# A change to a kernel

A Trainium2 kernel in raw Bass. Each change is traced through the code before it is run; then its result is given, and at the end why.

## The inputs

From the reference program:

~~~python
D_MODEL = 1024
BATCH = 1
SEQ = 512
DEPTH = 1
MEM_LEN = 256
CONV_CH = D_MODEL
CONV_K = 31
DIFF_HEADS = D_MODEL // 128
DIFF_HEAD_DIM = 64
DIFF_V_DIM = 2 * DIFF_HEAD_DIM
DIFF_WIDTH = DIFF_HEADS * DIFF_V_DIM
X_HEADS = 4
X_HEAD_DIM = D_MODEL // X_HEADS
X_WIDTH = X_HEADS * X_HEAD_DIM
N_BRANCH = 3
Q_BLOCK = 128
IN_SIZES = (
    2 * CONV_CH,
    CONV_CH,
    DIFF_WIDTH,
    DIFF_WIDTH,
    DIFF_WIDTH,
    DIFF_WIDTH,
    X_WIDTH,
    X_WIDTH,
    N_BRANCH * D_MODEL,
)
IN_COLS = sum(IN_SIZES)
IN_SPLITS = tuple(int(c) for c in np.cumsum(IN_SIZES)[:-1])
MIX_A = D_MODEL // 2
MIX_B = D_MODEL - MIX_A
CHUNK = 128
A_GROUPS = 4
A_GROUP_DIM = MIX_A // A_GROUPS
B_HEAD_DIM = 64
B_HEADS = MIX_B // B_HEAD_DIM
LORA_W = 64
LORA_A = 64
LORA_G = 160
RWKV_COLS = 3 * MIX_B + LORA_W + LORA_A + LORA_G
IN_COLS_2 = 2 * MIX_A + RWKV_COLS
FFN_HIDDEN = ((8 * D_MODEL + 3 * 256 - 1) // (3 * 256)) * 256
ALPHA = (2 * DEPTH) ** 0.25
LN_EPS = 1e-5
def setup_inputs(seed=0):
    out = dict(first_inputs(seed))
    for name, value in second_inputs(seed + 1).items():
        if name != "x":
            out[name + "_2"] = value
    return out
def setup_inputs(seed=0):
    import zlib
    import numpy as np
    out = dict(_drawn_inputs(seed))
    spreads = {}
    factors = {'mem_norm_g': 8.0,
     'conv_dw_b': 7.106,
     'conv_ln_g': 5.176,
     'conv_ln_b': 31.511,
     'diff_qn_g': 4.538,
     'diff_kn_g': 4.833,
     'lambda_q1': 3.237,
     'lambda_q2': 200.0,
     'diff_subln_g': 4.407,
     'x_qn_g': 8.0,
     'x_kn_g': 8.0,
     'emb_ln_b_2': 2.793,
     'b_ada_2': 4.839,
     'sg_ln_g_2': 29.589,
     'sg_ln_b_2': 64.0,
     'b_s_2': 7.138,
     'w_up_2': 8.0,
     'a0_2': 8.0,
     'a_up_2': 3.065,
     'k_k_2': 182.474,
     'k_a_2': 8.0,
     'r_k_2': 3.428,
     'lnx_g_2': 28.423,
     'lnx_b_2': 64.0,
     'ln1_b_2': 2.82,
     'ln2_b_2': 2.905}
    for name, (base, spread) in spreads.items():
        noise = np.random.default_rng([zlib.crc32(name.encode()), seed]).standard_normal(out[name].shape)
        drawn = base * np.exp(spread * noise) if base else spread * noise
        out[name] = __import__('jax').numpy.asarray(drawn.astype(out[name].dtype))
    for name, factor in factors.items():
        out[name] = (out[name] * factor).astype(out[name].dtype)
    return out
~~~

## The kernel

This version passes the check below. Parts that the changes do not touch are left out, as marked.

~~~python
import math
import numpy as np
import concourse.bass as bass
from concourse import mybir
FP32 = mybir.dt.float32
FP32R = mybir.dt.float32r
ACT = mybir.ActivationFunctionType
ALU = mybir.AluOpType
AX = mybir.AxisListType.X
P = 128
D = 1024
S = 512
M = 256
KT = D // P
TT = S // P
MT = M // P
CONV_K = 31
PAD = CONV_K - 1
HEADS = 8
HALF = 64
X_HEADS = 4
X_DIM = D // X_HEADS
# ... lines 23 to 34 left out
RAW, SPLIT = 4, 3
# ... lines 36 to 61 left out
        for pair in range(KT // 2):
# ... lines 63 to 81 left out
    for half in range(2):
# ... lines 83 to 102 left out
    for half in range(2):
# ... lines 104 to 109 left out
    for half in range(2):
# ... lines 111 to 125 left out
    def up(self, *key):
        self.count += self.step
        if self.counting:
            assert key not in self.value, key
            self.value[key] = self.count
        assert self.value[key] == self.count, key
        return self.sem, self.step
    def at(self, *key):
        return self.sem, self.value.get(key, 1) if self.counting else self.value[key]
# ... lines 135 to 139 left out
    def up(self):
        self.count += 1
        return self.sem, 1
# ... lines 143 to 149 left out
    def take(self, engine, signal, *key):
        if self.free is not None:
            engine.wait_ge(*self.free[0].at(*self.free[1]))
        self.free = (signal, key)
        return self.ap
# ... lines 155 to 157 left out
    def take(self, engine, use, signal, *key):
        place = self.places[self.uses % len(self.places)]
        self.uses += 1
        assert self.of.get(use, place.ap) is place.ap, use
        self.of[use] = place.ap
        return place.take(engine, signal, *key)
# ... lines 164 to 174 left out
        self.nc, self.at, self.end = nc, at, end
# ... lines 176 to 184 left out
def view(t):
    return t.bitcast(FP32)
# ... lines 187 to 192 left out
def build(nc, dram, out):
# ... lines 194 to 199 left out
    def signal(name, step=1):
        signals.append(Signal(nc.alloc_semaphore(name), step))
        return signals[-1]
# ... lines 203 to 205 left out
    def ring(aps):
        rings.append(Ring([Place(ap) for ap in aps]))
        return rings[-1]
# ... lines 209 to 233 left out
    conv = here("conv_out", [P, KT, S])
# ... lines 235 to 242 left out
    u_pad = [here(f"conv_in{n}", [P, PAD + S]) for n in range(2)]
# ... lines 244 to 250 left out
    v_x = here.pair("v_x", [P, MT, D])
# ... lines 252 to 313 left out
    hidden += [here.pair(f"hidden{n}", [P, S]) for n in range(19, FT)]
    ln_rows += [here(f"ln_rows{n}", [P, S]) for n in range(2, 4)]
    banks = [nc.alloc_psum_tensor(f"bank{n}", [P, 512], FP32) for n in range(8)]
    bank_places = [Place(bank[:, :]) for bank in banks]
    def bank_ring(numbers):
# ... lines 319 to 324 stand in the diff
    def place_ring(numbers, extra=()):
        rings.append(Ring([places[n] for n in numbers] + [Place(t[:, :]) for t in extra]))
        return rings[-1]
    conv_gate_ring, sq_ring, conv_r_ring = place_ring((0, 1)), place_ring((2, 3, 4)), place_ring((5,))
    silu_ring, norm_ring, norm_ring_q = place_ring((6, 7, 10)), place_ring((8, 9, 0, 1)), place_ring((8, 9))
# ... lines 330 to 340 left out
    def column(name, n=0):
        at = COLUMN_AT[name] + n
        return columns[:, at:at + 1]
# ... lines 344 to 361 left out
    def cut(n, size=P):
        return slice(n * size, (n + 1) * size)
# ... lines 364 to 370 left out
    dve_own = chain("dve_own")
# ... lines 372 to 376 left out
    taken = {"act": signal("taken_act"), "dve": signal("taken_dve")}
    x_loaded = [signal(f"x{t}_loaded", 16) for t in range(TT)]
    mem_loaded = [signal(f"mem{t}_loaded", 16) for t in range(MT)]
    again_loaded = [signal(f"x_again{t}_loaded", 16) for t in range(TT)]
    c_loaded, lam_loaded = signal("c_loaded", 16), signal("lam_loaded", 16)
    ws_loaded, lora_loaded = signal("ws_loaded", 16), signal("lora_loaded", 16)
    rows_loaded = signal("rows_loaded", 16)
    stored = signal("out_stored", 16)
# ... lines 385 to 391 stand in the diff
    y_added, y_hi, y_lo = signal("y_added"), signal("y_hi"), signal("y_lo")
    norm_sq, norm_sum, norm_r = signal("norm_sq"), signal("norm_sum"), signal("norm_r")
    norm_hi, norm_lo = signal("norm_hi"), signal("norm_lo")
    v_hi, v_lo = signal("v_hi"), signal("v_lo")
# ... lines 396 to 416 left out
    def start_pass():
        progress.update(hi=0, lo=0)
# ... lines 419 to 423 left out
    def activate(act, o, i, func, bias=0.0, scale=1.0, accum=None):
        if func in (ACT.Exp, ACT.Ln) and table[0] != LN_EXP:
            act.preload_act_table_set(LN_EXP)
            table[0] = LN_EXP
        elif func not in (ACT.Exp, ACT.Ln, ACT.Copy, ACT.Square, ACT.Identity):
            table[0] = func
        if accum is None:
            return act.activation(o, i, func, bias=bias, scale=scale)
        return act.activation(o, i, func, bias=bias, scale=scale, accum_out=accum)
# ... lines 433 to 437 left out
    def feed_hi(act, count=1):
        for _ in range(count):
# ... lines 440 to 447 left out
            act.activation(parts[n % SPLIT][0][:, :], raw[u % RAW][:, :], ACT.Copy).then_inc(*weight_hi.up(u))
    def lo_ready(u):
        return weight_lo_pool.at(u) if u in by_pool else weight_lo.at(u)
    def split_lo(engine, u, ready):
        hi, lo = parts[turn_of[u] % SPLIT]
        engine.wait_ge(*weight_hi.at(u))
        engine.tensor_tensor(lo[:, :], raw[u % RAW][:, :], view(hi[:, :]), ALU.subtract).then_inc(*ready.up(u))
# ... lines 455 to 485 left out
    def pool_program(pool):
# ... lines 487 to 493 left out
        for n in range(2):
            pool.memset(u_pad[n][:, 0:PAD], 0.0).then_inc(*pool_own.up())
# ... lines 496 to 501 left out
        for t in range(MT):
            pool.dma_start(mem_in[t][:, :], dram["mem"][cut(t), :]).then_inc(*mem_loaded[t].up())
# ... lines 504 to 533 left out
        for half in range(2):
# ... lines 535 to 583 left out
    def feature_unit(pe, label, bank, rhs, width=S, mid=None):
        u = index[label]
        hi, lo = parts[turn_of[u] % SPLIT]
        pe.wait_ge(*lo_ready(u))
        for k in range(KT):
            done = mm3(pe, bank[:, 0:width], (hi[:, cut(k)], lo[:, cut(k)]), (rhs[0][:, k, 0:width], rhs[1][:, k, 0:width]),
# ... lines 590 to 593 left out
    def token_unit(pe, label, pair, out_banks, lhs):
        u = index[(*label, pair)]
        hi, lo = parts[turn_of[u] % SPLIT]
        tiles, last = TILES[label[0]], pair == KT // 2 - 1
        pe.wait_ge(*lo_ready(u))
        for t in range(tiles):
            for j in range(2):
                k = 2 * pair + j
                done = mm3(pe, out_banks[t], (lhs[0][:, k, cut(t)], lhs[1][:, k, cut(t)]),
                           (hi[:, cut(j, 512)], lo[:, cut(j, 512)]), k == 0, k == KT - 1)
            if last:
                done.then_inc(*product.up(*label, "tile", t))
        if not last:
            done.then_inc(*product.up(*label, pair))
    def unit_bank(pe, label):
        return units.take(pe, label, taken[TAKEN_BY[label[0]]], *label)
# ... lines 610 to 617 stand in the diff
            done = pe.transpose(bank[:, cut(t)], tiles[t][:, cut(k)], ident[:, :])
        done.then_inc(*turned.up(what, k))
    def pe_program(pe):
        pe.wait_ge(*consts.at())
        pe_turn_rows(pe, "x", x_in, TT)
        pe.wait_ge(*turned_lo.at("x", KT - 1))
        for n in range(KT):
            feature_unit(pe, ("conv_b", n), unit_bank(pe, ("conv_b", n)), h_T)
            feature_unit(pe, ("conv_a", n), unit_bank(pe, ("conv_a", n)), h_T)
            feature_unit(pe, ("conv_gate", n), unit_bank(pe, ("conv_gate", n)), h_T)
            if n in (2, 3):
                for k in range(4 * (n - 2), 4 * (n - 1)):
                    pe_turn_rows_at(pe, "mem", mem_in, MT, k)
            feature_unit(pe, ("merge", 0, n), unit_bank(pe, ("merge", 0, n)), h_T)
            if n:
                pe_conv_mean(pe, n - 1)
        pe_keys(pe)
        pe.wait_ge(*branch_lo.at("conv", KT - 1))
        for d in range(KT):
# ... lines 637 to 644 left out
    def pe_conv_mean(pe, n):
        bank = stats.take(pe, "mean", conv_centred, KT - 1) if n == 0 else stats["mean"]
        pe.wait_ge(*conv_done.at(n))
        done = pe.matmul(bank, ones_all[:, :], conv[:, n, :], start=n == 0, stop=n == KT - 1)
        if n == KT - 1:
            done.then_inc(*conv_mean.up())
    def pe_conv_squares(pe, n):
        bank = stats.take(pe, "conv_sq", conv_r) if n == 0 else stats["conv_sq"]
        pe.wait_ge(*conv_sq.at(n))
# ... lines 654 to 667 stand in the diff
                pe_conv_mean(pe, KT - 1)
            if 3 <= i < 7:
                pe_conv_squares(pe, 2 * (i - 3))
                pe_conv_squares(pe, 2 * (i - 3) + 1)
            if i == 5:
                key_sum(1)
        for half in range(2):
            out_banks = [units.take(pe, ("xv", half, t), v_lo, "x", half, t) for t in range(MT)]
            for pair in range(KT // 2):
                token_unit(pe, ("xv", half), pair, out_banks, mem_T)
                if half == 0 and pair in (0, 2):
                    key_sum(2 + pair // 2)
    def pe_cross_scores(pe, h, t):
        bank = side.take(pe, ("xs", h, t), expd, "x", h, t)
        if t == 0:
            pe.wait_ge(*norm_lo.at("xq", h, 1))
        for c in range(2):
            done = mm3(pe, bank[:, 0:M], (q_x[h % 2][0][:, c, cut(t)], q_x[h % 2][1][:, c, cut(t)]),
                       (k_x[0][:, 2 * h + c, :], k_x[1][:, 2 * h + c, :]), c == 0, c == 1)
        done.then_inc(*score.up("x", h, t))
    def pe_cross_turn(pe, h, t):
        bank = side.take(pe, ("xt", h, t), p_lo, "x", h, t)
        pe.wait_ge(*mixed.at("x", h, t))
        for j in range(MT):
            done = pe.transpose(bank[:, cut(j)], p_ring["x", h, t][:, cut(j)], ident[:, :])
        done.then_inc(*p_turned.up("x", h, t))
    def pe_cross_value(pe, h, c):
        bank = side.take(pe, ("xo", h, c), o_gated, "x", h, c)
# ... lines 696 to 698 left out
        for j in range(MT):
            done = mm3(pe, bank, (v_x[0][:, j, cols], v_x[1][:, j, cols]), (p_T[0][:, j, :], p_T[1][:, j, :]), j == 0,
                       j == MT - 1)
        done.then_inc(*value.up("x", h, c))
    def pe_cross(pe):
# ... lines 704 to 709 left out
        def query_sum():
            bank = stats.take(pe, ("xq", h), norm_r, "xq", h)
            for c in range(2):
                pe.wait_ge(*norm_sq.at("xq", h, c))
# ... lines 714 to 717 left out
        pe.wait_ge(*norm_lo.at("xk", X_HEADS - 1, 1))
        pe.wait_ge(*v_lo.at("x", 1, MT - 1))
# ... lines 720 to 763 left out
        bank = side.take(pe, ("dt", h, t), p_lo, "d", h, t)
# ... lines 765 to 768 left out
    def pe_diff_value(pe, h):
        bank = side.take(pe, ("do", h), o_normed, h)
        pe.wait_ge(*p_lo.at("d", h, TT - 1))
        if h % 4 == 0:
            pe.wait_ge(*v_lo.at("d", h // 4, TT - 1))
# ... lines 774 to 778 left out
        bank = stats.take(pe, ("do", h), o_r, h)
        pe.wait_ge(*o_sq.at(h))
        pe.matmul(bank, ones_all[:, :], o_ring[h], start=True, stop=True).then_inc(*o_sum.up(h))
    def pe_qk_sum(pe, what, h):
        bank = stats.take(pe, (what, h), norm_r, what, h)
        pe.wait_ge(*norm_sq.at(what, h))
        pe.matmul(bank, ones_head[:, :], norm_ring_d[what, h], start=True, stop=True).then_inc(*norm_sum.up(what, h))
    def pe_differential(pe):
# ... lines 787 to 806 left out
        for h in range(HEADS):
# ... lines 808 to 812 left out
            if h in DV_AT:
                half = DV_AT[h]
                out_banks = [side.take(pe, ("dv", half, t), v_lo, "d", half, t) for t in range(TT)]
# ... lines 816 to 840 left out
    def pe_first_out(pe):
        pe.wait_ge(*y_lo.at(KT - 1))
        for half in range(2):
            places = side if half == 0 else half_places
            out_banks = [places.take(pe, ("w_out", half, t), row_ready, "x1", t, half) for t in range(TT)]
            for pair in range(KT // 2):
                token_unit(pe, ("w_out", half), pair, out_banks, h_T)
    def pe_second_in(pe):
        pe_turn_rows(pe, "emb", x_rows, TT)
        pe.wait_ge(*turned_lo.at("emb", KT - 1))
        for n in range(4):
            feature_unit(pe, ("pu", n), unit_bank(pe, ("pu", n)), h2_T)
        out_banks = [side.take(pe, ("pv", t), sg_gelu, t) for t in range(TT)]
        for pair in range(KT // 2):
# ... lines 855 to 869 left out
        bank = wide.take(pe, ("w", f), act_f, f, "log_w")
        pe.matmul(bank, lora_w[0:HALF, cols], lora_in[0:HALF, :], start=True, stop=True).then_inc(*pe_f.up(f, "w"))
        bank = wide.take(pe, ("a", f), act_f, f, "a")
        pe.matmul(bank, lora_w[HALF:P, cols], lora_in[HALF:P, :], start=True, stop=True).then_inc(*pe_f.up(f, "a"))
        yield
        bank = stats.take(pe, ("kk", f), dve_f, f, "clamped")
# ... lines 876 to 880 left out
        bank = stats.take(pe, ("bonus", f), dve_f, f, "bonus")
# ... lines 882 to 911 left out
        bank = wide.take(pe, ("NT", f, half), dve_c, f, half, "N")
# ... lines 913 to 938 left out
        bank = wide.take(pe, ("LkV", f, half), act_c, f, half, "LkV")
# ... lines 940 to 944 left out
        bank = wide.take(pe, ("GH", f, half), act_c, f, half, "GH")
# ... lines 946 to 982 left out
        bank = wide.take(pe, ("later", f), dve_s, f, "later")
# ... lines 984 to 988 left out
        bank = wide.take(pe, ("mean", f), dve_s, f, "centred")
# ... lines 990 to 992 left out
        bank = wide.take(pe, ("var", f), act_s, f, "r")
# ... lines 994 to 996 left out
        bank = wide.take(pe, ("gate", f), dve_s, f, "y")
# ... lines 998 to 1018 left out
        for half in range(2):
# ... lines 1020 to 1022 left out
    def pe_second_out(pe):
# ... lines 1024 to 1026 left out
        for half in range(2):
            places = side if half == 0 else half_places
            out_banks = [places.take(pe, ("w_out_2", half, t), moved, "mix", t, half) for t in range(TT)]
            for pair in range(KT // 2):
                token_unit(pe, ("w_out_2", half), pair, out_banks, (Mix(0), Mix(1)))
    def pe_ffn(pe):
        pe_turn_rows(pe, "ln1", x_rows, TT)
        pe.wait_ge(*turned_lo.at("ln1", KT - 1))
# ... lines 1035 to 1038 left out
        out_banks = {(t, half): last_places.take(pe, ("ffn", t, half), moved, "ffn", t, half)
                     for t in range(TT) for half in range(2)}
        for n in range(FT):
            u = index["ffn_out", n]
            hi, lo = parts[turn_of[u] % SPLIT]
            pe.wait_ge(*lo_ready(u))
            pe.wait_ge(*hidden_lo.at(n))
            for t in range(TT):
                for half in range(2):
                    done = mm3(pe, out_banks[t, half], (hidden[n][0][:, cut(t)], hidden[n][1][:, cut(t)]),
                               (hi[:, cut(half, 512)], lo[:, cut(half, 512)]), n == 0, n == FT - 1)
# ... lines 1050 to 1053 left out
    def act_root(act, o, i, log, scale, bias, got):
        activate(act, log, i, ACT.Ln, bias=bias, scale=scale).then_inc(*act_own.up())
        act.wait_ge(*act_own.last())
        activate(act, o, log, ACT.Exp, scale=-0.5).then_inc(*got)
    def act_square_rows(act, what, t, source, loaded):
        act.wait_ge(*loaded.at())
        activate(act, junk[:, :], source[:, :], ACT.Square, accum=spot(what, "sq", t)).then_inc(*act_own.up())
        act.wait_ge(*act_own.last())
# ... lines 1062 to 1068 stand in the diff
        activate(act, o, units[label], func).then_inc(*taken["act"].up(*label))
    def act_norm_root(act, what, h, bank, o, size, width=S):
        act.wait_ge(*norm_sum.at(what, h))
        act_root(act, o[:, 0:width], bank[:, 0:width], o[:, 0:width], 1.0 / size, EPS6, norm_r.up(what, h))
    def act_branch_hi(act, name, n, source, step):
        act.wait_ge(*step)
        act.activation(branch[0][:, n, :], source, ACT.Copy).then_inc(*branch_hi.up(name, n))
    def act_program(act):
# ... lines 1077 to 1082 left out
            act_turned(act, "x", h_T[0], "norm_g", k, S)
        for n in range(KT):
            feed_hi(act)
            act_take(act, ("conv_b", n), conv_gate_ring.take(act, n, taken["dve"], "conv_a", n), ACT.Sigmoid)
            feed_hi(act)
# ... lines 1088 to 1093 stand in the diff
                    act_square_rows(act, "mem", t, mem_in[t], mem_loaded[t])
                act.wait_ge(*c_loaded.at())
                activate(act, silu_row[:, :], silu_row[:, :], ACT.Silu).then_inc(*silu_row_ready.up())
# ... lines 1097 to 1102 stand in the diff
        act_differential(act)
        act_first_out(act)
        act_second_in(act)
# ... lines 1106 to 1119 stand in the diff
                act.activation(k_x[0][:, 2 * h + c, :], norm_ring["xk", h, c][:, 0:M], ACT.Copy).then_inc(
                    *norm_hi.up("xk", h, c))
        def centred_squares(n):
            o = sq_ring.take(act, ("conv", n), conv_summed, n)
            act.wait_ge(*conv_centred.at(n))
            act.activation(o, conv[:, n, :], ACT.Square).then_inc(*conv_sq.up(n))
# ... lines 1126 to 1145 left out
        act_root(act, r, stats["conv_sq"], r, 1.0 / D, EPS5, conv_r.up())
        for n in range(KT):
            o = silu_ring.take(act, n, branch_lo, "conv", n)
            act.wait_ge(*conv_normed.at(n))
            activate(act, o, conv[:, n, :], ACT.Silu, bias=column("conv_ln_b", n), scale=column("conv_ln_g", n)).then_inc(
                *conv_silu.up(n))
            if n:
                act_branch_hi(act, "conv", n - 1, silu_ring[n - 1], conv_gated.at(n - 1))
# ... lines 1154 to 1160 left out
        act_branch_hi(act, "conv", KT - 1, silu_ring[KT - 1], conv_gated.at(KT - 1))
        root(3)
        key_hi(3)
        for half in range(2):
            feed_hi(act, 4 if half else 1)
            for t in range(MT):
                act.wait_ge(*product.at("xv", half, "tile", t))
                act.activation(v_x[0][:, t, cut(half, 512)], units["xv", half, t], ACT.Copy).then_inc(*v_hi.up("x", half, t))
    def act_cross(act):
        def exps(h, t):
            o = p_ring.take(act, ("x", h, t), p_turned, "x", h, t)
            act.wait_ge(*top.at("x", h, t))
            activate(act, o[:, 0:M], side["xs", h, t][:, 0:M], ACT.Exp, bias=spot("x", h % 2, t, "top"),
                     accum=spot("x", h % 2, t, "sum")).then_inc(*expd.up("x", h, t))
        def turns(h, t):
# ... lines 1176 to 1178 left out
            act.activation(p_T[0][:, :, cut(t)], grid(side["xt", h, t][:, 0:M]), ACT.Copy).then_inc(*p_hi.up("x", h, t))
        def squares(h):
            for c in range(2):
                o = norm_ring_q.take(act, ("xq", h, c), norm_lo, "xq", h, c)
                act.wait_ge(*product.at("xq", 2 * h + c))
                act.activation(o, units["xq", 2 * h + c], ACT.Square).then_inc(*norm_sq.up("xq", h, c))
        def query_hi(h):
            for c in range(2):
                if h > 1 and c == 0:
                    act.wait_ge(*score.at("x", h - 2, TT - 1))
                act.wait_ge(*taken["dve"].at("xq", 2 * h + c))
                act.activation(q_x[h % 2][0][:, c, :], norm_ring_q["xq", h, c], ACT.Copy).then_inc(*norm_hi.up("xq", h, c))
# ... lines 1191 to 1244 left out
    def act_differential(act):
# ... lines 1246 to 1252 left out
        def turns(h, t):
# ... lines 1254 to 1256 left out
            act.activation(a_T[0][:, 0:t + 1, cut(t)], grid(side["dt", h, t][:, 0:(t + 1) * P]), ACT.Copy).then_inc(
                *p_hi.up("d", h, t))
        def square(what, h):
            o = norm_ring_d.take(act, (what, h), norm_lo, what, h)
            act.wait_ge(*product.at(what, h))
            act.activation(o, units[what, h], ACT.Square).then_inc(*norm_sq.up(what, h))
        def qk_hi(what, h, pair):
            if h > 1:
                act.wait_ge(*score.at("d", h - 2, TT - 1, 1))
            act.wait_ge(*taken["dve"].at(what, h))
            act.activation(pair[0][:, :], norm_ring_d[what, h], ACT.Copy).then_inc(*norm_hi.up(what, h))
        def o_square(h):
            o = o_ring.take(act, h, o_gated, "d", h)
            act.wait_ge(*value.at("d", h))
            act.activation(o, side["do", h], ACT.Square).then_inc(*o_sq.up(h))
# ... lines 1272 to 1279 left out
        activate(act, lam[:, 2:4], lam[:, 0:2], ACT.Exp).then_inc(*lam_exp.up())
        for h in range(HEADS):
# ... lines 1282 to 1302 left out
            if h in DV_AT:
                half = DV_AT[h]
                feed_hi(act, KT // 2)
                for t in range(TT):
# ... lines 1307 to 1309 left out
                    act.activation(v_d[0][:, t, :], side["dv", half, t], ACT.Copy).then_inc(*v_hi.up("d", half, t))
# ... lines 1311 to 1354 left out
    def act_y_hi(act, d):
        act.wait_ge(*y_added.at(2, d))
        act.activation(h_T[0][:, d, :], y_T[:, d, :], ACT.Copy).then_inc(*y_hi.up(d))
# ... lines 1358 to 1364 left out
    def act_modulated(act, what, hi, n, k):
        full = act_ring.take(act, (what, k), turned_lo, what, k)
        act.wait_ge(*turned.at(what, k))
        activate(act, full, side[what, k], ACT.Identity, bias=fold[:, 2 * n + 1, k:k + 1], scale=fold[:, 2 * n, k:k + 1]).then_inc(
            *act_own.up())
        act.wait_ge(*act_own.last())
        act.activation(hi[:, k, :], full, ACT.Copy).then_inc(*turned_hi.up(what, k))
    def act_second_in(act):
# ... lines 1373 to 1378 left out
        act.activation(w_sp[0][:, :], w_s[:, :], ACT.Copy).then_inc(*wsp_hi.up())
# ... lines 1380 to 1383 left out
        for t in range(TT):
            v = sg_ring.take(act, t, sg_lo, t)
            act.wait_ge(*product.at("pv", 0, "tile", t))
            activate(act, v, side["pv", t], ACT.Gelu_apprx_tanh).then_inc(*sg_gelu.up(t))
        for n in range(15):
# ... lines 1389 to 1391 left out
            act.activation(o[:, 1:1 + S], units["rwkv", n], ACT.Copy).then_inc(*taken["act"].up("rwkv", n))
            if n in (0, 2, 4, 6):
# ... lines 1394 to 1398 left out
                act.activation(v_sg[0][:, :], sg_ring[t], ACT.Copy).then_inc(*sg_hi.up(t))
            if n in (4, 6, 8, 10):
                t = n // 2 - 2
                act.wait_ge(*sg_out.at(t, "gated"))
                act.activation(y_a[0][:, :, cut(t)], grid(s_out_ring[t]), ACT.Copy).then_inc(*ya_hi.up(t))
        act.wait_ge(*shift_done.at(14))
        activate(act, lora_in[0:HALF, :], lora_in[0:HALF, :], ACT.Tanh).then_inc(*lora_ready.up("tanh"))
        activate(act, gd_T[:, :, :], gd_T[:, :, :], ACT.Sigmoid).then_inc(*lora_ready.up("gd"))
    def act_features(act, f):
# ... lines 1408 to 1410 left out
        activate(act, f_logw[:, :], wide["w", f], ACT.Sigmoid, bias=column("w0_2", f)).then_inc(*act_f.up(f, "log_w"))
        act.wait_ge(*pe_f.at(f, "a"))
        activate(act, f_a[:, :], wide["a", f], ACT.Sigmoid, bias=column("a0_2", f)).then_inc(*act_f.up(f, "a"))
        if f:
            act.wait_ge(*pe_f.at(f - 1, "bonus"))
        act.activation(f_sq[:, :], k_T[:, f, :], ACT.Square, scale=column("k_k_2", f)).then_inc(*act_f.up(f, "sq"))
        yield
        act.wait_ge(*dve_f.at(f, "before"))
        activate(act, f_logw[:, :], f_logw[:, :], ACT.Exp).then_inc(*act_f.up(f, "w_before"))
        yield
        act.wait_ge(*dve_f.at(f, "clamped"))
        activate(act, f_sq[:, :], f_sq[:, :], ACT.Ln, scale=2.0 ** LOG2_SHIFT).then_inc(*act_own.up())
        act.wait_ge(*act_own.last())
        activate(act, f_sq[:, :], f_sq[:, :], ACT.Exp, bias=SHIFT, scale=-0.5).then_inc(*act_f.up(f, "kk_r"))
# ... lines 1425 to 1427 left out
        activate(act, f_wall[:, :], f_total[:, :], ACT.Exp).then_inc(*act_f.up(f, "w_all"))
        yield
        act.wait_ge(*dve_f.at(f, "last_w"))
        activate(act, f_wall[:, :], f_total[:, :], ACT.Exp, scale=-1.0).then_inc(*act_f.up(f, "inverse"))
        yield
        act.wait_ge(*dve_f.at(f, "to_end"))
        activate(act, f_wall[:, :], f_wall[:, :], ACT.Exp).then_inc(*act_f.up(f, "end"))
        yield
        yield
        for n in range(4):
# ... lines 1438 to 1440 left out
            act.activation(feature[f % 2][1][n][:, :, :], grid(wide["tok", f, n]), ACT.Copy).then_inc(*act_f.up(f, "tok", n))
            if n % 2:
                yield
    def act_half(act, f, half):
# ... lines 1445 to 1450 left out
        for level in range(1, 6):
            act.wait_ge(*pe_c.at(f, half, "WX", level))
            act.activation(W[:, :, :], grid(wide["WX", f, half, level]), ACT.Copy).then_inc(*act_c.up(f, half, "W", level))
# ... lines 1454 to 1456 left out
        act.activation(LkV, grid(wide["LkV", f, half][:, 0:4 * HALF], HALF), ACT.Copy).then_inc(*act_c.up(f, half, "LkV"))
        yield
        act.wait_ge(*pe_c.at(f, half, "GH"))
        act.activation(X[:, :, :], grid(wide["GH", f, half]), ACT.Copy).then_inc(*act_c.up(f, half, "GH"))
        yield
        act.wait_ge(*pe_c.at(f, half, "QY"))
        act.activation(k_T[:, f, tok2], wide["Yo", f, half][:, 0:2 * P], ACT.Copy).then_inc(*act_c.up(f, half, "y0"))
# ... lines 1464 to 1466 left out
    def act_states(act, f):
# ... lines 1468 to 1473 left out
        act.activation(s_sq[:, :], k_T[:, f, :], ACT.Square).then_inc(*act_s.up(f, "sq"))
# ... lines 1475 to 1479 left out
        act.activation(y_b[:, f, 0, :], k_T[:, f, :], ACT.Copy).then_inc(*yb_hi.up(f))
# ... lines 1481 to 1487 left out
    def act_gate_rows(act, v):
        for half in range(2):
            act.wait_ge(*gate_sum.at(v, half))
            act.activation(gate_tiles[v][half][:, :], units["gate", v, half], ACT.Copy).then_inc(*gate_row.up(v, half))
# ... lines 1492 to 1494 left out
    def act_ffn(act):
# ... lines 1496 to 1499 left out
        for n in range(FT):
# ... lines 1501 to 1504 left out
            act.wait_ge(*taken["dve"].at("ffn_u", n))
            act.activation(hidden[n][0][:, :], gate, ACT.Copy).then_inc(*hidden_hi.up(n))
# ... lines 1507 to 1512 left out
    def fused(dve, o, a, scalar, b, op0, op1):
        return dve.scalar_tensor_tensor(out=o, in0=a, scalar=scalar, in1=b, op0=op0, op1=op1)
    def dve_rest(dve, o, full, hi, step):
        dve.wait_ge(*step)
# ... lines 1517 to 1523 stand in the diff
        dve.tensor_scalar(source[:, :], source[:, :], spot(what, "r", t), None, ALU.mult).then_inc(*row_ready.up(what, t))
    def dve_branch_lo(dve, name, n, source):
        dve_rest(dve, branch[1][:, n, :], source, branch[0][:, n, :], branch_hi.at(name, n)).then_inc(*branch_lo.up(name, n))
    def dve_row_stat(dve, what, t, source, pieces):
        found = spot(ROW_SPOT[what], t, "stats", n=6 * pieces)
# ... lines 1529 to 1536 left out
    def dve_program(dve):
# ... lines 1538 to 1543 left out
        for n in range(KT):
            feed_lo(dve)
            dve.wait_ge(*taken["act"].at("conv_b", n))
            dve.wait_ge(*product.at("conv_a", n))
            mult(dve, u_pad[n % 2][:, PAD:PAD + S], units["conv_a", n], conv_gate_ring[n]).then_inc(*taken["dve"].up("conv_a", n))
            if n == 1:
                for t in range(MT):
                    dve_root_rows(dve, "mem", t, mem_in[t])
            dve_taps(dve, n)
        dve_keys(dve)
        for d in range(KT):
            feed_lo(dve)
            dve.wait_ge(*taken["act"].at("merge", 0, d))
            dve.wait_ge(*product.at("proj", 0, d))
            mult(dve, y_T[:, d, :], units["proj", 0, d], y_T[:, d, :]).then_inc(*taken["dve"].up("proj", 0, d))
        dve_cross(dve)
        dve_differential(dve)
        dve_first_out(dve)
        dve_second_in(dve)
        dve_rwkv(dve)
        dve_second_out(dve)
        dve_ffn(dve)
# ... lines 1566 to 1578 stand in the diff
                for k in range(4 * (n - 2), 4 * (n - 1)):
                    dve_turned(dve, "mem", mem_T, "mem_norm_g", k, M)
    def dve_keys(dve):
        def centre(n):
            if n == 0:
                dve.wait_ge(*conv_mean.at())
            fused(dve, conv[:, n, :], stats["mean"], -1.0 / D, conv[:, n, :], ALU.mult, ALU.add).then_inc(*conv_centred.up(n))
# ... lines 1586 to 1592 stand in the diff
                dve_rest(dve, k_x[1][:, 2 * h + c, :], norm_ring["xk", h, c][:, 0:M], k_x[0][:, 2 * h + c, :],
                         norm_hi.at("xk", h, c)).then_inc(*norm_lo.up("xk", h, c))
        def normed(n):
            mult(dve, conv[:, n, :], conv[:, n, :], conv_r_ring[0]).then_inc(*conv_normed.up(n))
        feed_lo(dve, 2)
# ... lines 1598 to 1612 left out
        for n in range(KT):
# ... lines 1614 to 1617 left out
            if n:
                dve_branch_lo(dve, "conv", n - 1, silu_ring[n - 1])
# ... lines 1620 to 1624 left out
                feed_lo(dve)
        dve_branch_lo(dve, "conv", KT - 1, silu_ring[KT - 1])
        key_full(3)
        key_lo(3)
        for half in range(2):
            feed_lo(dve, 4 if half else 1)
            for t in range(MT):
                dve_rest(dve, v_x[1][:, t, cut(half, 512)], units["xv", half, t], v_x[0][:, t, cut(half, 512)],
                         v_hi.at("x", half, t)).then_inc(*v_lo.up("x", half, t))
    def dve_cross(dve):
        def tops(h, t):
            dve.wait_ge(*score.at("x", h, t))
            dve.tensor_reduce(spot("x", h % 2, t, "top"), side["xs", h, t][:, 0:M], AX, ALU.max, negate=True).then_inc(
                *top.up("x", h, t))
        def mix(h, t):
            p = p_ring["x", h, t][:, 0:M]
# ... lines 1641 to 1644 left out
        def turns(h, t):
            dve_rest(dve, p_T[1][:, :, cut(t)], grid(side["xt", h, t][:, 0:M]), p_T[0][:, :, cut(t)],
                     p_hi.at("x", h, t)).then_inc(*p_lo.up("x", h, t))
        def query_full(h):
            dve.wait_ge(*norm_r.at("xq", h))
            for c in (1, 0):
                fused(dve, norm_ring_q["xq", h, c], units["xq", 2 * h + c], x_gain[:, c:c + 1], norm_ring_q["xq", h, 0], ALU.mult,
                      ALU.mult).then_inc(*taken["dve"].up("xq", 2 * h + c))
        def query_lo(h):
            for c in range(2):
                dve_rest(dve, q_x[h % 2][1][:, c, :], norm_ring_q["xq", h, c], q_x[h % 2][0][:, c, :],
                         norm_hi.at("xq", h, c)).then_inc(*norm_lo.up("xq", h, c))
        def gate(h, c):
            n = 2 * h + c
            dve.wait_ge(*taken["act"].at("x_gate", n))
            dve.wait_ge(*value.at("x", h, c))
            mult(dve, x_gate_ring[n], side["xo", h, c], x_gate_ring[n]).then_inc(*o_gated.up("x", h, c))
        dve.tensor_scalar(x_gain[:, :], vector_columns("x_qn_g", 2), X_DIM ** -0.5, None, ALU.mult).then_inc(*dve_own.up())
# ... lines 1663 to 1714 left out
    def dve_add_branch(dve, b, d, gates):
        dve.wait_ge(*taken["act"].at("merge", b, d))
        dve.wait_ge(*product.at("proj", b, d))
        mult(dve, gates[d], units["proj", b, d], gates[d]).then_inc(*taken["dve"].up("proj", b, d))
        dve.wait_ge(*taken["dve"].at("proj", b, d))
        dve.tensor_tensor(y_T[:, d, :], y_T[:, d, :], gates[d], ALU.add).then_inc(*y_added.up(b, d))
    def dve_differential(dve):
# ... lines 1722 to 1736 left out
        def mix(h, t):
# ... lines 1738 to 1746 left out
            fused(dve, s0, s1, second, s0, ALU.mult, ALU.add).then_inc(*mixed.up("d", h, t))
# ... lines 1748 to 1750 left out
        def qk_full(what, h, gain):
            dve.wait_ge(*norm_r.at(what, h))
            fused(dve, norm_ring_d[what, h], units[what, h], gain, norm_ring_d[what, h], ALU.mult, ALU.mult).then_inc(
                *taken["dve"].up(what, h))
        def qk_lo(what, h, pair):
            dve_rest(dve, pair[1][:, :], norm_ring_d[what, h], pair[0][:, :], norm_hi.at(what, h)).then_inc(*norm_lo.up(what, h))
        def out_gated(h):
            dve.wait_ge(*o_r.at(h))
            fused(dve, o_ring[h], side["do", h], o_gain, o_ring[h], ALU.mult, ALU.mult).then_inc(*o_normed.up(h))
            dve.wait_ge(*o_normed.at(h))
            dve.wait_ge(*taken["act"].at("d_gate", h))
# ... lines 1762 to 1768 left out
        dve.tensor_scalar(q_gain, column("diff_qn_g"), HALF ** -0.5, None, ALU.mult).then_inc(*dve_own.up())
        dve.tensor_scalar(o_gain, column("diff_subln_g"), 1.0 - LAMBDA_INIT, None, ALU.mult).then_inc(*dve_own.up())
# ... lines 1771 to 1775 left out
        for h in range(HEADS):
# ... lines 1777 to 1797 left out
            if h in DV_AT:
                half = DV_AT[h]
                feed_lo(dve, KT // 2)
                for t in range(TT):
                    dve_rest(dve, v_d[1][:, t, :], side["dv", half, t], v_d[0][:, t, :], v_hi.at("d", half, t)).then_inc(
# ... lines 1803 to 1842 left out
    def dve_y_lo(dve, d):
        dve_rest(dve, h_T[1][:, d, :], y_T[:, d, :], h_T[0][:, d, :], y_hi.at(d)).then_inc(*y_lo.up(d))
    def dve_fold(dve):
# ... lines 1846 to 1850 left out
        for n, (gain, shift, shift_v) in enumerate((("emb_ln_g_2", "emb_ln_b_2", 0), ("ln1_g_2", "ln1_b_2", 3))):
            fused(dve, fold[:, 2 * n, :], mod[:, shift_v + 1, :], 1.0, vector_columns(gain), ALU.add, ALU.mult).then_inc(
                *dve_own.up())
            fused(dve, fold[:, 2 * n + 1, :], mod[:, shift_v + 1, :], 1.0, vector_columns(shift), ALU.add, ALU.mult).then_inc(
# ... lines 1855 to 1879 left out
    def dve_modulated(dve, what, pair, k):
        dve_rest(dve, pair[1][:, k, :], act_ring[what, k], pair[0][:, k, :], turned_hi.at(what, k)).then_inc(
# ... lines 1882 to 1887 left out
    def dve_second_in(dve):
        for k in range(KT):
            dve_modulated(dve, "emb", h2_T, k)
        dve_rest(dve, w_sp[1][:, :], w_s[:, :], w_sp[0][:, :], wsp_hi.at()).then_inc(*wsp_lo.up())
# ... lines 1892 to 1897 left out
        for n in range(15):
            feed_lo(dve)
            p, change = shifted_ring[n], change_ring.take(dve, n, shift_done, n)
            dve.wait_ge(*taken["act"].at("rwkv", n))
# ... lines 1902 to 1907 left out
            fused(dve, target, change, column("mu_shift_2", n), p[:, 1:1 + S], ALU.mult, ALU.add).then_inc(*shift_done.up(n))
            if n in (0, 2, 4, 6):
                dve_spatial(dve, n // 2)
            if n in (3, 5, 7, 9):
# ... lines 1912 to 1914 left out
                dve.tensor_tensor(s, side["sg", t], rows[2][:, :], ALU.add).then_inc(*sg_out.up(t))
                dve.wait_ge(*sg_out.at(t))
                mult(dve, grid(s), grid(s), u_T[:, :, cut(t)]).then_inc(*sg_out.up(t, "gated"))
            if n in (4, 6, 8, 10):
                t = (n - 4) // 2
                dve_rest(dve, y_a[1][:, :, cut(t)], grid(s_out_ring[t]), y_a[0][:, :, cut(t)], ya_hi.at(t)).then_inc(*ya_lo.up(t))
    def dve_spatial(dve, t):
# ... lines 1922 to 1931 left out
        dve_rest(dve, v_sg[1][:, :], v, v_sg[0][:, :], sg_hi.at(t)).then_inc(*sg_lo.up(t))
    def dve_features(dve, f):
# ... lines 1934 to 1941 left out
        dve.tensor_tensor(f_logw[:, :], f_total[:, :], f_logw[:, :], ALU.subtract).then_inc(*dve_f.up(f, "before"))
        yield
        dve.wait_ge(*pe_f.at(f, "kk"))
        dve.tensor_scalar(f_sq[:, :], stats["kk", f], 1e-24, None, ALU.max).then_inc(*dve_f.up(f, "clamped"))
# ... lines 1946 to 1949 left out
        fused(dve, f_kk[:, :], K_f, column("k_k_2", f), f_sq[:, :], ALU.mult, ALU.mult).then_inc(*dve_f.up(f, "kk"))
        dve.wait_ge(*dve_f.at(f, "kk"))
        fused(dve, A_f, f_kk[:, :], -1.0, f_logw[:, :], ALU.mult, ALU.mult).then_inc(*dve_f.up(f, "A"))
        mult(dve, f_kk[:, :], f_kk[:, :], f_a[:, :]).then_inc(*dve_f.up(f, "b"))
        yield
        dve.tensor_scalar(f_a[:, :], f_a[:, :], column("k_a_2", f), one_minus_ka[:, f:f + 1], ALU.mult, ALU.add).then_inc(
# ... lines 1956 to 1959 left out
        fused(dve, f_sq[:, :], R_f, column("r_k_2", f), f_a[:, :], ALU.mult, ALU.mult).then_inc(*dve_f.up(f, "rk"))
# ... lines 1961 to 1982 left out
        mult(dve, V_f, stats["bonus", f], V_f).then_inc(*dve_f.up(f, "bonus"))
# ... lines 1984 to 2072 left out
        for half in range(2):
# ... lines 2074 to 2137 left out
        for half in range(2):
# ... lines 2139 to 2202 left out
        at = COLUMN_AT[name]
# ... lines 2204 to 2231 left out
~~~

## The check

Each version is built for the chip and then run in the instruction-level simulator with its race detector on. The run must end, and the outputs must be finite and agree with the reference within bounds. A version can fail by a data race, a semaphore race, a deadlock, NaN or inf, wrong values, a read of memory that it has not written, or a refusal by the build. The simulator fills memory that was never written with NaN and refuses most reads of bytes that still belong to an earlier tile.

## Change 1, to the kernel above

~~~diff
--- before.py
+++ after.py
@@ -319,6 +319,8 @@
         rings.append(Ring([bank_places[n] for n in numbers]))
         return rings[-1]
     units, stats, side = bank_ring((0, 1, 2)), bank_ring((3,)), bank_ring((4, 5, 6, 7))
+    mem_places, key_places, key_sums = bank_ring((6, 7)), bank_ring((6, 7, 0, 1)), bank_ring((2,))
+    conv_places = ring([bank[:, :] for bank in banks[4:6]])
     wide = bank_ring((0, 1, 2, 4, 5, 6, 7))
     half_places, last_places = bank_ring((0, 1, 2, 3)), bank_ring(range(8))
     places = [Place(t[:, :]) for t in (*scratch, *more)]
@@ -385,7 +387,8 @@
     silu_row_ready = signal("silu_row_ready")
     rooted = signal("row_rooted")
     turned, turned_hi, turned_lo = signal("turned"), signal("turned_hi"), signal("turned_lo")
-    conv_done, conv_mean, conv_centred = signal("conv_done"), signal("conv_mean"), signal("conv_centred")
+    conv_tapped, conv_done = signal("conv_tapped"), signal("conv_done")
+    conv_mean, conv_centred = signal("conv_mean"), signal("conv_centred")
     conv_sq, conv_summed, conv_r = signal("conv_sq"), signal("conv_summed"), signal("conv_r")
     conv_normed, conv_silu, conv_gated = signal("conv_normed"), signal("conv_silu"), signal("conv_gated")
     branch_hi, branch_lo = signal("branch_hi"), signal("branch_lo")
@@ -610,8 +613,10 @@
     def pe_turn_rows(pe, what, tiles, count):
         for k in range(KT):
             pe_turn_rows_at(pe, what, tiles, count, k)
+    def turn_places(what):
+        return mem_places if what == "mem" else side
     def pe_turn_rows_at(pe, what, tiles, count, k):
-        bank = side.take(pe, (what, k), turned_lo, what, k)
+        bank = turn_places(what).take(pe, (what, k), turned_lo, what, k)
         for t in range(count):
             if k == 0:
                 pe.wait_ge(*row_ready.at(what, t))
@@ -654,14 +659,14 @@
         pe.matmul(bank, ones_all[:, :], sq_ring["conv", n], start=n == 0, stop=n == KT - 1).then_inc(*conv_summed.up(n))
     def pe_keys(pe):
         def key_sum(h):
-            bank = (units if h < 2 else stats).take(pe, ("k_sum", h), norm_r, "xk", h)
+            bank = (key_sums if h < 2 else stats).take(pe, ("k_sum", h), norm_r, "xk", h)
             for c in range(2):
                 pe.wait_ge(*norm_sq.at("xk", h, c))
                 done = pe.matmul(bank[:, 0:M], ones_all[:, :], norm_ring["xk", h, c][:, 0:M], start=c == 0, stop=c == 1)
             done.then_inc(*norm_sum.up("xk", h))
         pe.wait_ge(*turned_lo.at("mem", KT - 1))
         for i in range(KT):
-            bank = side.take(pe, ("xk", i), taken["dve"], "xk", i)
+            bank = key_places.take(pe, ("xk", i), taken["dve"], "xk", i)
             feature_unit(pe, ("xk", i), bank, mem_T, M)
             if i == 2:
                 key_sum(0)
@@ -1062,7 +1067,7 @@
         act_root(act, spot(what, "r", t), spot(what, "sq", t), spot(what, "ln", t), 1.0 / D, EPS6, rooted.up(what, t))
     def act_turned(act, what, hi, gain, k, width):
         act.wait_ge(*turned.at(what, k))
-        activate(act, hi[:, k, 0:width], side[what, k][:, 0:width], ACT.Copy, scale=column(gain, k)).then_inc(
+        activate(act, hi[:, k, 0:width], turn_places(what)[what, k][:, 0:width], ACT.Copy, scale=column(gain, k)).then_inc(
             *turned_hi.up(what, k))
     def act_take(act, label, o, func):
         act.wait_ge(*product.at(*label))
@@ -1088,6 +1093,8 @@
             act_take(act, ("conv_gate", n), conv_gates[:, n, :], ACT.Silu)
             feed_hi(act)
             act_take(act, ("merge", 0, n), y_T[:, n, :], ACT.Sigmoid)
+            if n:
+                act_conv_out(act, n - 1)
             feed_hi(act)
             if n == 0:
                 for t in range(MT):
@@ -1097,6 +1104,7 @@
             if n in (2, 3):
                 for k in range(4 * (n - 2), 4 * (n - 1)):
                     act_turned(act, "mem", mem_T[0], "mem_norm_g", k, M)
+        act_conv_out(act, KT - 1)
         act_keys(act)
         feed_hi(act, KT)
         act_cross(act)
@@ -1106,14 +1114,17 @@
         act_rwkv(act)
         act_second_out(act)
         act_ffn(act)
+    def act_conv_out(act, n):
+        act.wait_ge(*conv_tapped.at(n))
+        act.activation(conv[:, n, :], conv_places["conv", n], ACT.Copy).then_inc(*conv_done.up(n))
     def act_keys(act):
         def squares(h):
             for c in range(2):
                 o = norm_ring.take(act, ("xk", h, c), norm_lo, "xk", h, c)
                 act.wait_ge(*product.at("xk", 2 * h + c))
-                act.activation(o[:, 0:M], side["xk", 2 * h + c][:, 0:M], ACT.Square).then_inc(*norm_sq.up("xk", h, c))
+                act.activation(o[:, 0:M], key_places["xk", 2 * h + c][:, 0:M], ACT.Square).then_inc(*norm_sq.up("xk", h, c))
         def root(h):
-            act_norm_root(act, "xk", h, (units if h < 2 else stats)["k_sum", h], norm_ring["xk", h, 0], X_DIM, M)
+            act_norm_root(act, "xk", h, (key_sums if h < 2 else stats)["k_sum", h], norm_ring["xk", h, 0], X_DIM, M)
         def key_hi(h):
             for c in range(2):
                 act.wait_ge(*taken["dve"].at("xk", 2 * h + c))
@@ -1517,7 +1528,7 @@
         return dve.tensor_tensor(o, full, view(hi), ALU.subtract)
     def dve_turned(dve, what, pair, gain, k, width):
         dve.wait_ge(*turned_hi.at(what, k))
-        fused(dve, pair[1][:, k, 0:width], side[what, k][:, 0:width], column(gain, k), view(pair[0][:, k, 0:width]), ALU.mult,
+        fused(dve, pair[1][:, k, 0:width], turn_places(what)[what, k][:, 0:width], column(gain, k), view(pair[0][:, k, 0:width]), ALU.mult,
               ALU.subtract).then_inc(*turned_lo.up(what, k))
     def dve_root_rows(dve, what, t, source):
         dve.wait_ge(*rooted.at(what, t))
@@ -1566,13 +1577,16 @@
     def dve_taps(dve, n):
         def weight(j):
             return column("conv_dw", j * KT + n)
-        u, o = u_pad[n % 2], conv[:, n, :]
+        u = u_pad[n % 2]
+        if n == 0:
+            dve.wait_ge(*turned_lo.at("x", KT - 1))
+        o = conv_places.take(dve, ("conv", n), conv_done, n)
         dve.wait_ge(*taken["dve"].at("conv_a", n))
         dve.tensor_scalar(o, u[:, 0:S], weight(0), column("conv_dw_b", n), ALU.mult, ALU.add).then_inc(*dve_own.up())
         for j in range(1, CONV_K):
             dve.wait_ge(*dve_own.last())
             done = fused(dve, o, u[:, j:j + S], weight(j), o, ALU.mult, ALU.add)
-            done.then_inc(*(dve_own.up() if j < CONV_K - 1 else conv_done.up(n)))
+            done.then_inc(*(dve_own.up() if j < CONV_K - 1 else conv_tapped.up(n)))
             if j in (7, 15, 23):
                 feed_lo(dve)
             if j == 24 and n in (2, 3):
@@ -1586,7 +1600,7 @@
         def key_full(h):
             dve.wait_ge(*norm_r.at("xk", h))
             for c in (1, 0):
-                fused(dve, norm_ring["xk", h, c][:, 0:M], side["xk", 2 * h + c][:, 0:M], column("x_kn_g", c),
+                fused(dve, norm_ring["xk", h, c][:, 0:M], key_places["xk", 2 * h + c][:, 0:M], column("x_kn_g", c),
                       norm_ring["xk", h, 0][:, 0:M], ALU.mult, ALU.mult).then_inc(*taken["dve"].up("xk", 2 * h + c))
         def key_lo(h):
             for c in range(2):
~~~

### Trace

1. Hunks in diff order.
- Rings: `mem_places` on banks 6,7; `key_places` on 6,7,0,1; `key_sums` on 2, all from the shared `bank_places`. `conv_places` has new `Place` objects over banks 4,5.
- Signals: `conv_tapped` is new; `conv_done` is now raised by ScalarE.
- `turn_places`: "mem" transposes go to `mem_places` (2 banks), the others stay on `side` (4 banks).
- `pe_keys`: the sums for h<2 move from `units` to bank 2; the key products move from `side` to `key_places`.
- `act_turned`: reads through `turn_places`.
- ACT program: `act_conv_out(n - 1)` after the merge take, and one more after the loop. It copies PSUM bank 4/5 into `conv`.
- `act_keys`, `dve_turned`, `key_full`: the names follow the new rings.
- `dve_taps`: the accumulator `o` is in PSUM bank 4/5, with a wait on `turned_lo` x 7 at n=0; the last tap raises `conv_tapped`.

2. Do banks 4,5 pass safely from the x transposes to `conv_places`? `side` has 4 places, so x k=0..7 use banks 4,5,6,7,4,5,6,7. DVE's `fused` for x k follows its wait on `turned_hi`, so the ACT read is over. `dve.wait_ge(*turned_lo.at("x", KT - 1))` covers DVE's own last reads. For the way back, PE waits on `branch_lo.at("conv", KT - 1)` after the keys, which lies behind all the `conv` copies. The separate `Place` objects do no harm here.

3. Are the tap operands legal? `in0` is `u` in SBUF and `in1` is `o` in PSUM, fp32, with an fp32 output to PSUM. The Trainium skill allows at most one PSUM tensor input for a VectorE instruction, and 4-byte writes. That holds. S=512 fp32 is 2 KiB, one bank. Each tap waits on `dve_own.last()` before the next. The last tap signals `conv_tapped`, and ACT waits on it. Reuse at n=2 takes bank 4 and waits on `conv_done` 0.

4. Can `conv_done` arrive when PE needs it? `pe_conv_mean(n - 1)` waits on `conv_done` n-1. ACT issues that copy after the merge take n, and PE has issued merge n before it asks. That order is consistent by itself.

5. The mem transposes on two banks, n=2. PE's order is conv_b 2, conv_a 2, conv_gate 2, then `for k in range(4 * (n - 2), 4 * (n - 1))`, which is k=0,1,2,3, and only then `feature_unit(pe, ("merge", 0, n), ...)`.
 - k=0: `mem_places` use 0, bank 6; its last user was x k=6, whose `turned_lo` is already raised.
 - k=1: use 1, bank 7; x k=7 likewise.
 - k=2: use 2, 2 % 2 = 0, bank 6 again. `Place.take` waits on the stored pair, which is now (`turned_lo`, mem, 0).

 Before the change k=0..3 had four different banks, so none of them waited for another of the same trip.

6. Who raises `turned_lo` mem 0? DVE does, in `dve_turned` at j == 24 of `dve_taps(2)`, after `dve.wait_ge(*turned_hi.at(what, k))`. `turned_hi` mem 0 comes from ACT's `act_turned(act, "mem", ...)`. Where does ACT stand in trip 2? Its lines are the conv_gate take, `feed_hi(act)`, `act_take(act, ("merge", 0, n), ...)`, `act_conv_out(act, n - 1)`, `feed_hi(act)`, and then `if n in (2, 3):` with `act_turned`. `act_take` begins with `act.wait_ge(*product.at(*label))`, here product (merge, 0, 2).

7. Who raises that product? Only PE's `feature_unit` for merge 0 of n=2, which is issued after the four transposes. The cycle is therefore: PE at mem k=2 waits for `turned_lo` mem 0; DVE waits for `turned_hi` mem 0; ACT waits for product merge 0,2; PE has that instruction behind its own wait. Could an earlier ACT instruction serve mem 0? The printed ACT loop turns "mem" only in that block. Could the pool raise it? `turned_lo` and `turned_hi` are raised only in `dve_turned`, `dve_modulated`, `act_turned` and `act_modulated` in the printed lines. Could the wait be met by an older count? `turned_lo` is one counter; x leaves it at 8, and mem 0 is value 9. Nothing else raises it before that. The wait is unmeetable on every schedule.

8. The keys, briefly. i=0..7 use banks 6,7,0,1,6,7,0,1. i=4 waits for xk 0, whose `key_sum(0)` was issued at i=2; i=6 waits for xk 2, whose `key_sum(1)` was issued at i=5. Both are meetable.

9. `units` after the key loop: 4 × 8 = 32 uses, no longer 34, because both early sums left it. `("xv", 0, 0)` has 32 % 3 = 2, bank 2, free after `norm_r` xk 1. `("xv", 0, 1)` has 33 % 3 = 0, bank 0, whose last user is xk 6, so PE waits on `taken["dve"]` xk 6. That comes from `key_full(3)`, which needs `norm_r` xk 3, which needs `norm_sum` xk 3 from `key_sum(3)`. PE issues `key_sum(3)` only at pair 2 of half 0, after both `take` calls. This is a second cycle, later in the program. With 34 uses the half 0 tiles had banks 1 and 2, and the keys were on `side`.

10. Ranking: the first stop is step 5's, at n=2, k=2 of the mem transposes; step 9's would stop the kernel even if the first were absent. Steps 2 and 3 show no race or operand fault ahead of it. The forecast is that PE, ACT and DVE wait on each other and the run never ends.

Verdict before the run: it deadlocks (chance of passing: 2 in 100).

### Result

The version deadlocked.

~~~text
DeadlockException: Deadlock detected!
simulate(): machine quiescent with 37 timeline(s) still parked — deadlock:
  core 0 I-274: parked on SemWait { wait: SyncWait { sync_type: semaphore, id: 112, ant_name: Some("weight_lo_pool"), wait_mode: sem_ge_imm, wait_value: Some(12), wait_reg: None }, receive_overhead_ns: 0 }
  core 0 I-3369: parked on SemWait { wait: SyncWait { sync_type: semaphore, id: 135, ant_name: Some("turned_hi"), wait_mode: sem_ge_imm, wait_value: Some(9), wait_reg: None }, receive_overhead_ns: 7 }
  core 0 I-6595: parked on SemWait { wait: SyncWait { sync_type: semaphore, id: 109, ant_name: Some("weight_hi"), wait_mode: sem_ge_imm, wait_value: Some(15), wait_reg: None }, receive_overhead_ns: 35 }
[cut]
~~~

## Trying a fix

Steps 5 to 7 found it: `turned_hi` at 9 is DVE waiting for mem 0. The `weight_hi` 15 and `weight_lo_pool` 12 waits are likely held up behind ACT; the cut message omits PE. Two transposes per trip, and `xv` on `side`, also mend step 9.

~~~diff
--- before.py
+++ after.py
@@ -631,6 +631,6 @@
             feature_unit(pe, ("conv_a", n), unit_bank(pe, ("conv_a", n)), h_T)
             feature_unit(pe, ("conv_gate", n), unit_bank(pe, ("conv_gate", n)), h_T)
-            if n in (2, 3):
-                for k in range(4 * (n - 2), 4 * (n - 1)):
+            if n in (2, 3, 4, 5):
+                for k in range(2 * (n - 2), 2 * (n - 1)):
                     pe_turn_rows_at(pe, "mem", mem_in, MT, k)
             feature_unit(pe, ("merge", 0, n), unit_bank(pe, ("merge", 0, n)), h_T)
@@ -678,5 +678,5 @@
                 key_sum(1)
         for half in range(2):
-            out_banks = [units.take(pe, ("xv", half, t), v_lo, "x", half, t) for t in range(MT)]
+            out_banks = [side.take(pe, ("xv", half, t), v_lo, "x", half, t) for t in range(MT)]
             for pair in range(KT // 2):
                 token_unit(pe, ("xv", half), pair, out_banks, mem_T)
@@ -1102,6 +1102,6 @@
                 act.wait_ge(*c_loaded.at())
                 activate(act, silu_row[:, :], silu_row[:, :], ACT.Silu).then_inc(*silu_row_ready.up())
-            if n in (2, 3):
-                for k in range(4 * (n - 2), 4 * (n - 1)):
+            if n in (2, 3, 4, 5):
+                for k in range(2 * (n - 2), 2 * (n - 1)):
                     act_turned(act, "mem", mem_T[0], "mem_norm_g", k, M)
         act_conv_out(act, KT - 1)
@@ -1177,5 +1177,5 @@
             for t in range(MT):
                 act.wait_ge(*product.at("xv", half, "tile", t))
-                act.activation(v_x[0][:, t, cut(half, 512)], units["xv", half, t], ACT.Copy).then_inc(*v_hi.up("x", half, t))
+                act.activation(v_x[0][:, t, cut(half, 512)], side["xv", half, t], ACT.Copy).then_inc(*v_hi.up("x", half, t))
     def act_cross(act):
         def exps(h, t):
@@ -1590,6 +1590,6 @@
             if j in (7, 15, 23):
                 feed_lo(dve)
-            if j == 24 and n in (2, 3):
-                for k in range(4 * (n - 2), 4 * (n - 1)):
+            if j == 24 and n in (2, 3, 4, 5):
+                for k in range(2 * (n - 2), 2 * (n - 1)):
                     dve_turned(dve, "mem", mem_T, "mem_norm_g", k, M)
     def dve_keys(dve):
@@ -1644,5 +1644,5 @@
             feed_lo(dve, 4 if half else 1)
             for t in range(MT):
-                dve_rest(dve, v_x[1][:, t, cut(half, 512)], units["xv", half, t], v_x[0][:, t, cut(half, 512)],
+                dve_rest(dve, v_x[1][:, t, cut(half, 512)], side["xv", half, t], v_x[0][:, t, cut(half, 512)],
                          v_hi.at("x", half, t)).then_inc(*v_lo.up("x", half, t))
     def dve_cross(dve):
~~~

Each trip now takes banks 6 and 7 once, and the next trip waits only for work of the trip before. The first `xv` half gets banks 4 and 5, after PE waited for the last `conv_done`; the second gets 6 and 7. `units` stands at 32 and `side` at 12, the old remainders. The risk is a left-out line that counts on the mem transposes ending by trip 3, or a hidden third cycle; a pass is likelier than not. Chance of passing: 80 in 100.

The patched version passed the check.

The run confirms the two edits together; it did not test the `xv` edits alone, and the patched version was not run on a chip. It cures both cycles. The mem transposes now end at trip 5, not 3, and `xv` half 0 takes banks 4 and 5 before PE's wait on `branch_lo`. Their `Place` objects do not know `conv_places`; the wait on `conv_done` in `pe_conv_mean(pe, KT - 1)` guards them. That the two weight waits follow ACT is a guess at left-out lines. So is the remark that the cut message omits PE: `pe.wait_ge(*lo_ready(u))` can wait on `weight_lo_pool` too, and the message names no engine.

## Why change 1 failed

A place may be taken again on an engine only if its release does not need an instruction that stands behind that take on the same engine. This comes from the code. Before the change, `side` gave the four mem transposes of a trip different banks, and the keys were on `side`, so `xv` half 0 on `units` did not wait for a key product. That each engine has its own instruction stream and that engines synchronize only through semaphores is stated by the Trainium skill ("Trainium Architecture — The Big Picture"), so a chip should hang too.

The trace in hindsight. Steps 5 to 7 decided it. Step 7 rested partly on left-out lines: the signal raised by `dve_modulated` is cut off, though the waits found do not depend on it. Step 9's second cycle recounts correctly, but no run met it, since the first cycle stops earlier. The patched version does not have it: `side` gives half 0 banks 4 and 5 and half 1 banks 6 and 7, whose last keys, xk 4 and xk 5, need `key_sum(2)`, issued by PE in half 0.

To carry over. When a bank ring is made smaller or its users are moved, recount which take gets which bank, over all rings that share its places. For each take that reuses a place, check that its release does not need, directly or through other engines, an instruction issued later on that same engine.
